# Two-layer decoder: gated short convolution, then stick-breaking attention, with adaptive norms

A Trainium2 kernel in Tile, and a series of changes to it. Each change is traced through the code, then its result is given.

Activations stay transposed, 1024 channels as eight 128-partition tiles and 1024 tokens along the free dimension, and float32 operands are split into `float32r` high and low parts so that a projection takes three TensorE matmuls per weight tile. In the first layer the `j == 0` projections start from gain-scaled inputs `xh`/`xl`, and `late` applies `rbc_a` and a shift bias to them afterwards; the other columns use the fully normalised rows `nh`/`nl`. Staging tiles, `nh`/`nl` and later `x1h`/`x1l` share the 16 slots of tag `xk`, half-row temporaries share the ten slots of tag `s`, and first-layer projections rotate through the PSUM tags `mm`, `z` and `tr`. The second layer projects pairs of heads, builds the stick-breaking products with a VectorE scan over sigmoids, and spills gated outputs to DRAM before the last projection and norm. Tracked reads and writes order the engines; a tile takes its slot at its first write and returns it after its last access.

## The reference

~~~python
import math
import jax, jax.numpy as jnp
from jax import lax
import numpy as np
D_MODEL = 1024
BATCH = 1
SEQ = 1024
DEPTH = 2
N_A = max(1, DEPTH // 2)
N_B = DEPTH - N_A
D_CONV = D_MODEL
CONV_K = 3
N_HEADS = 16
HEAD_DIM = D_MODEL // N_HEADS
D_ATTN = N_HEADS * HEAD_DIM
Q_BLOCK = 128
EPS = 1e-6
kernel_name = "yoco_shortconv_stickbreaking_adaln"
def rmsnorm(x, g):
    xf = x.astype(jnp.float32)
    y = xf * lax.rsqrt(jnp.mean(xf * xf, axis=-1, keepdims=True) + EPS)
    return (y * g.astype(jnp.float32)).astype(x.dtype)
def modulation(c, w, b, n):
    m = jax.nn.silu(c) @ w + b
    return jnp.split(m, n, axis=-1)
def modulated_norm(x, g, shift, scale):
    return rmsnorm(x, g) * (1.0 + scale[:, None, :]) + shift[:, None, :]
def causal_dwconv(u, w):
    return lax.conv_general_dilated(
        u, w[:, None, :].astype(u.dtype), window_strides=(1,),
        padding=[(CONV_K - 1, 0)], dimension_numbers=("NWC", "WIO", "NWC"),
        feature_group_count=u.shape[-1])
def short_conv_layer(x, c, mod_w, mod_b, norm_g, w_in, conv_w, w_out):
    shift, scale, gate = modulation(c, mod_w, mod_b, 3)
    h = modulated_norm(x, norm_g, shift, scale)
    proj = h @ w_in
    b_gate, c_gate, u, z = jnp.split(proj, 4, axis=-1)
    y = b_gate * causal_dwconv(c_gate * u, conv_w)
    y = y * jax.nn.silu(z)
    return x + gate[:, None, :] * (y @ w_out)
def stick_breaking_attention(q, k, v):
    seq = q.shape[2]
    inv_sqrt_d = 1.0 / math.sqrt(q.shape[-1])
    outs = []
    for i in range(seq // Q_BLOCK):
        q0 = i * Q_BLOCK
        kend = q0 + Q_BLOCK
        qb = q[:, :, q0:kend].astype(jnp.float32)
        kb = k[:, :, :kend].astype(jnp.float32)
        vb = v[:, :, :kend]
        z = jnp.einsum('bhqd,bhkd->bhqk', qb, kb) * inv_sqrt_d
        qpos = q0 + jnp.arange(Q_BLOCK)[:, None]
        kpos = jnp.arange(kend)[None, :]
        mask = kpos < qpos
        log_beta = jax.nn.log_sigmoid(z)
        log_1m_beta = jnp.where(mask, log_beta - z, 0.0)
        suffix = lax.cumsum(log_1m_beta, axis=3, reverse=True) - log_1m_beta
        a = jnp.where(mask, jnp.exp(log_beta + suffix), 0.0)
        outs.append(jnp.einsum('bhqk,bhkd->bhqd', a.astype(vb.dtype), vb))
    return jnp.concatenate(outs, axis=2)
def split_heads(t):
    b, s, _ = t.shape
    return t.reshape(b, s, N_HEADS, HEAD_DIM).transpose(0, 2, 1, 3)
def stick_breaking_layer(x, c, k, v, mod_w, mod_b, norm_g, w_qz, w_out):
    shift, scale, gate = modulation(c, mod_w, mod_b, 3)
    h = modulated_norm(x, norm_g, shift, scale)
    proj = h @ w_qz
    q, z = jnp.split(proj, 2, axis=-1)
    o = stick_breaking_attention(split_heads(q), k, v)
    b, _, s, _ = o.shape
    o = o.transpose(0, 2, 1, 3).reshape(b, s, D_ATTN)
    o = o * jax.nn.silu(z)
    return x + gate[:, None, :] * (o @ w_out)
def setup_inputs(seed: int = 0) -> dict:
    key = jax.random.key(seed)
    ks = jax.random.split(key, 20)
    D = D_MODEL
    nrm = lambda k, shape, s: jax.random.normal(k, shape, jnp.float32) * s
    return {
        "x": nrm(ks[0], (BATCH, SEQ, D), 1.0),
        "c": nrm(ks[1], (BATCH, D), 1.0),
        "a_mod_w": nrm(ks[2], (N_A, D, 3 * D), 0.02),
        "a_mod_b": nrm(ks[3], (N_A, 3 * D), 0.01),
        "a_norm_g": 1.0 + nrm(ks[4], (N_A, D), 0.02),
        "a_w_in": nrm(ks[5], (N_A, D, 4 * D_CONV), D ** -0.5),
        "a_conv_w": nrm(ks[6], (N_A, CONV_K, D_CONV), CONV_K ** -0.5),
        "a_w_out": nrm(ks[7], (N_A, D_CONV, D), D_CONV ** -0.5),
        "kv_mod_w": nrm(ks[8], (D, 2 * D), 0.02),
        "kv_mod_b": nrm(ks[9], (2 * D,), 0.01),
        "kv_norm_g": 1.0 + nrm(ks[10], (D,), 0.02),
        "w_kv": nrm(ks[11], (D, 2 * D_ATTN), D ** -0.5),
        "b_mod_w": nrm(ks[12], (N_B, D, 3 * D), 0.02),
        "b_mod_b": nrm(ks[13], (N_B, 3 * D), 0.01),
        "b_norm_g": 1.0 + nrm(ks[14], (N_B, D), 0.02),
        "b_w_qz": nrm(ks[15], (N_B, D, 2 * D_ATTN), D ** -0.5),
        "b_w_out": nrm(ks[16], (N_B, D_ATTN, D), D_ATTN ** -0.5),
        "final_norm_g": 1.0 + nrm(ks[17], (D,), 0.02),
    }
def reference(x, c, a_mod_w, a_mod_b, a_norm_g, a_w_in, a_conv_w, a_w_out,
              kv_mod_w, kv_mod_b, kv_norm_g, w_kv,
              b_mod_w, b_mod_b, b_norm_g, b_w_qz, b_w_out, final_norm_g):
    k = v = None
    for layer in range(DEPTH):
        if layer < N_A:
            x = short_conv_layer(x, c, a_mod_w[layer], a_mod_b[layer], a_norm_g[layer],
                                 a_w_in[layer], a_conv_w[layer], a_w_out[layer])
        else:
            if layer == N_A:
                kv_shift, kv_scale = modulation(c, kv_mod_w, kv_mod_b, 2)
                hkv = modulated_norm(x, kv_norm_g, kv_shift, kv_scale)
                k_flat, v_flat = jnp.split(hkv @ w_kv, 2, axis=-1)
                k, v = split_heads(k_flat), split_heads(v_flat)
            j = layer - N_A
            x = stick_breaking_layer(x, c, k, v, b_mod_w[j], b_mod_b[j], b_norm_g[j],
                                     b_w_qz[j], b_w_out[j])
    return rmsnorm(x, final_norm_g)
_drawn_inputs = setup_inputs
def setup_inputs(seed=0):
    import zlib
    import numpy as np
    out = dict(_drawn_inputs(seed))
    spreads = {}
    factors = {'a_mod_b': 3.91,
     'a_norm_g': 3.72,
     'kv_mod_b': 8.0,
     'kv_norm_g': 8.0,
     'b_mod_b': 8.0,
     'b_norm_g': 8.0,
     'final_norm_g': 2.885}
    for name, (base, spread) in spreads.items():
        noise = np.random.default_rng([zlib.crc32(name.encode()), seed]).standard_normal(out[name].shape)
        drawn = base * np.exp(spread * noise) if base else spread * noise
        out[name] = __import__('jax').numpy.asarray(drawn.astype(out[name].dtype))
    for name, factor in factors.items():
        out[name] = (out[name] * factor).astype(out[name].dtype)
    return out
~~~

## The kernel

This version passes the check below.

~~~python
import math
from contextlib import ExitStack
import concourse.bass as bass
import concourse.tile as tile
from concourse import mybir
from concourse._compat import with_exitstack
from concourse.masks import make_identity, make_upper_triangular
F32 = mybir.dt.float32
F32R = mybir.dt.float32r
AF = mybir.ActivationFunctionType
ALU = mybir.AluOpType
AX = mybir.AxisListType.X
P = 128
D = 1024
T = 1024
KT = D // P
HALF = 512
NH = T // HALF
DH = 64
NPAIR = 8
EPS = 1e-6
NSFX = 5
SPILL = NPAIR - 2
EARLY = 4
WARM = (6, 6, 3)
WARM_X = 8
REST = (0, 0, 4, 0, 0, 0, 0, 0)
CHUNKS = ((0, 512), (512, 768), (768, 1024))
C_C, C_AB, C_KVB, C_BB, C_AG, C_KVG, C_BG, C_FG, C_CW = 0, 8, 32, 48, 72, 80, 88, 96, 104
@with_exitstack
def decoder_kernel(ctx, tc, vecs, xT, a_mod, kv_mod, b_mod, w_in, w_out_a, w_kv, w_qz, w_out_b, outT):
    nc = tc.nc
    PSUM = bass.MemoryType.PSUM
    const = ctx.enter_context(tc.tile_pool(name="const", bufs=1))
    wpool = ctx.enter_context(tc.tile_pool(name="wpool", bufs=1))
    xk = ctx.enter_context(tc.tile_pool(name="xk", bufs=16))
    dram = ctx.enter_context(tc.tile_pool(name="dram", bufs=1, space=bass.MemoryType.DRAM))
    psum = ctx.enter_context(tc.tile_pool(name="psum", bufs=1, space=PSUM))
    PS_BUFS = {"mm": 2, "z": 2, "tr": 2, "o": 2}
    seq = [0]
    def ps_tile(tag):
        return psum.tile([P, HALF], F32, name=f"ps_{tag}", tag=tag, bufs=PS_BUFS[tag])
    def ps_any():
        tags = ("mm", "z", "tr")
        seq[0] += 1
        return ps_tile(tags[seq[0] % len(tags)])
    vec = const.tile([P, 128], F32, name="vec")
    nc.sync.dma_start(vec, vecs)
    ident = const.tile([P, P], F32, name="ident")
    make_identity(nc, ident)
    floor = const.tile([P, HALF + P], F32, name="floor")
    nc.gpsimd.memset(floor[:, :HALF], 0.0)
    make_upper_triangular(nc, floor[:, HALF:])
    minus = const.tile([P, 1], F32, name="minus")
    nc.gpsimd.memset(minus, -1.0)
    cs = const.tile([P, 8], F32, name="cs")
    nc.scalar.activation(cs, vec[:, C_C:C_C + 8], AF.Sigmoid)
    nc.vector.tensor_mul(cs, cs, vec[:, C_C:C_C + 8])
    one = const.tile([P, 1], F32, name="one")
    nc.gpsimd.memset(one, 1.0)
    x1_dram = dram.tile([KT, P, T], F32, name="x1_dram")
    og_dram = [dram.tile([NPAIR, P, T], F32, name=f"og_{part}") for part in ("hi", "lo")]
    def raw_tile():
        return wpool.tile([P, KT * P], F32, name="raw", tag="raw", bufs=3)
    def sum_groups(out, src):
        n = src.shape[1] // P
        for c0 in range(0, n, 4):
            w = min(4, n - c0)
            ps = ps_tile("o")
            for i in range(w):
                nc.tensor.transpose(ps[:, i * P:(i + 1) * P], src[:, (c0 + i) * P:(c0 + i + 1) * P], ident)
            nc.vector.tensor_reduce(out[:, c0:c0 + w], ps[:, :w * P].rearrange("p (n k) -> p n k", k=P), AX, ALU.add)
            yield slice(c0, c0 + w)
    def column_sums(out, src):
        for _ in sum_groups(out, src):
            pass
    def column_totals(terms, n):
        ps = ps_tile("o")[:, :n]
        for k, (src, factor) in enumerate(terms):
            for i in range(n):
                nc.tensor.matmul(ps[:, i:i + 1], lhsT=src[:, i * P:(i + 1) * P], rhs=factor,
                                 start=(k == 0 and i == 0), stop=(k == len(terms) - 1 and i == n - 1))
        return ps
    def gemv(w, part, stage=None):
        acc = tmp.tile([P, D], F32, name="gacc", tag="gacc", bufs=1)
        width = D if stage else HALF
        for kt in range(KT):
            for c0 in range(0, D, width):
                raw = stage() if stage else tmp.tile([P, HALF], F32, name="graw", tag="graw", bufs=3)
                nc.sync.dma_start(raw, w[kt * P:(kt + 1) * P, part * D + c0:part * D + c0 + width])
                sl = slice(c0, c0 + width)
                if kt == 0:
                    nc.vector.tensor_scalar(acc[:, sl], raw, cs[:, 0:1], None, op0=ALU.mult)
                else:
                    nc.vector.scalar_tensor_tensor(acc[:, sl], raw, cs[:, kt:kt + 1], acc[:, sl],
                                                   op0=ALU.mult, op1=ALU.add)
        return acc
    def warm(src, n):
        for _ in range(n):
            nc.tensor.matmul(ps_tile("z")[:, :P], lhsT=src[:, :P], rhs=src[:, :P], start=True, stop=True)
    def mod_vec(w, part, bias_col, name, stage=None, gain_col=None):
        acc = gemv(w, part, stage)
        s = const.tile([P, 8], F32, name="gsum", tag="gsum", bufs=2)
        v = const.tile([P, 8], F32, name=name)
        b0 = bias_col + 8 * part
        for c in sum_groups(s, acc):
            nc.vector.tensor_add(v[:, c], s[:, c], vec[:, b0 + c.start:b0 + c.stop])
            if gain_col is not None:
                nc.vector.scalar_tensor_tensor(v[:, c], v[:, c], 1.0, vec[:, gain_col + c.start:gain_col + c.stop],
                                               op0=ALU.add, op1=ALU.mult)
        return v
    def split(hi, lo, full, lo_eng):
        nc.scalar.activation(hi, full, AF.Copy)
        lo_eng.tensor_tensor(lo, full, hi.bitcast(F32), op=ALU.subtract)
    def load_weights(src, gain=None, hi_tag="whi", lo_tag="wlo", pool=None, bufs=2, stage=None, shift=None):
        raw = (stage or raw_tile)()
        nc.sync.dma_start(raw, src)
        hi = (pool or wpool).tile([P, KT * P], F32R, name="whi", tag=hi_tag, bufs=bufs)
        lo = (pool or wpool).tile([P, KT * P], F32R, name="wlo", tag=lo_tag, bufs=bufs)
        terms = raw if gain is None else scaled(raw, gain, shift)
        split(hi, lo, raw, nc.gpsimd)
        return terms, hi, lo
    def scaled(raw, gain, shift):
        terms = shift_terms(raw, shift)
        raw3 = raw.rearrange("p (k n) -> p k n", k=KT)
        nc.vector.tensor_tensor(raw3, raw3, gain.unsqueeze(2).broadcast_to([P, KT, P]), op=ALU.mult)
        return terms
    def shift_terms(raw, shift):
        acc = const.tile([P, P], F32, name="bacc", tag="bacc", bufs=3)
        nc.vector.tensor_scalar(acc, raw[:, 0:P], shift[:, 0:1], None, op0=ALU.mult)
        for kt in range(1, KT):
            nc.vector.scalar_tensor_tensor(
                acc, raw[:, kt * P:(kt + 1) * P], shift[:, kt:kt + 1], acc, op0=ALU.mult, op1=ALU.add)
        return acc
    def shift_bias(acc, tag):
        bias = const.tile([P, 1], F32, name="bias", tag="bias", bufs=8)
        ps = ps_tile(tag)
        nc.tensor.transpose(ps[:, :P], acc, ident)
        nc.vector.tensor_reduce(bias, ps[:, :P], AX, ALU.add)
        return bias
    def linear(ps, w, ah, al, sl, kts=range(KT)):
        hi, lo = w
        for kt in kts:
            wh, wl = hi[:, kt * P:(kt + 1) * P], lo[:, kt * P:(kt + 1) * P]
            nc.tensor.matmul(ps, lhsT=wh, rhs=ah[kt][:, sl], start=(kt == kts[0]), stop=False)
            nc.tensor.matmul(ps, lhsT=wh, rhs=al[kt][:, sl], start=False, stop=False)
            nc.tensor.matmul(ps, lhsT=wl, rhs=ah[kt][:, sl], start=False, stop=(kt == kts[-1]))
    def rms_columns(ssq, lo_t=0, hi_t=T, more=None, total=None):
        n = (hi_t - lo_t) // P
        v = const.tile([P, 8], F32, name="rv", tag="rv", bufs=2)[:, :n]
        y = const.tile([P, 8], F32, name="ry", tag="ry", bufs=2)[:, :n]
        t = const.tile([P, 8], F32, name="rt", tag="rt", bufs=2)[:, :n]
        if total is not None:
            pass
        elif more is None:
            column_sums(v, ssq[:, lo_t:hi_t])
            total = v
        else:
            total = column_totals([(ssq[:, lo_t:hi_t], one), (more, one)], n)
        nc.vector.tensor_scalar(v, total, 1.0 / D, EPS, op0=ALU.mult, op1=ALU.add)
        I32 = mybir.dt.int32
        nc.vector.tensor_scalar(t.bitcast(I32), v.bitcast(I32), 1, None, op0=ALU.arith_shift_right)
        nc.vector.tensor_scalar(y.bitcast(I32), t.bitcast(I32), -1.0, float(0x5F3759DF), op0=ALU.mult, op1=ALU.add)
        for _ in range(3):
            nc.vector.tensor_mul(t, y, y)
            nc.vector.scalar_tensor_tensor(t, t, -0.5, v, op0=ALU.mult, op1=ALU.mult)
            nc.vector.scalar_tensor_tensor(y, t, 1.5, y, op0=ALU.add, op1=ALU.mult)
        return y
    def row_block(y, c0, w):
        pb = ps_tile("o")
        for i in range(w):
            nc.tensor.transpose(pb[:, i * P:(i + 1) * P], y[:, c0 + i:c0 + i + 1].broadcast_to([P, P]), ident)
        return pb[:, :w * P]
    def rms_rows(y, rbc, lo_t=0, hi_t=T):
        n = (hi_t - lo_t) // P
        for c0 in range(0, n, 4):
            w = min(4, n - c0)
            nc.vector.tensor_copy(rbc[:, lo_t + c0 * P:lo_t + (c0 + w) * P], row_block(y, c0, w))
    def rms_scale(ssq, rbc, lo_t=0, hi_t=T):
        rms_rows(rms_columns(ssq, lo_t, hi_t), rbc, lo_t, hi_t)
    def halves():
        return [slice(h * HALF, (h + 1) * HALF) for h in range(NH)]
    papw = ExitStack()
    yk = papw.enter_context(tc.tile_pool(name="yk", bufs=16))
    tmp = papw.enter_context(tc.tile_pool(name="tmpa", bufs=1))
    def stile():
        return tmp.tile([P, HALF], F32, name="s", tag="s", bufs=10)
    rbc_a = const.tile([P, T], F32, name="rbc", tag="rbc", bufs=1)
    def ytile():
        return xk.tile([P, T], F32, name="stage", tag="xk")
    M_B, M_C, M_U, M_Z = 0, 1, 2, 3
    def gain_half(c, out):
        acc = tmp.tile([P, HALF], F32, name="hacc", tag="graw", bufs=3)
        cols = slice(D + c * HALF, D + (c + 1) * HALF)
        for kt in range(0, KT, 2):
            raw = ytile()
            nc.sync.dma_start(raw.rearrange("p (k n) -> p k n", k=2),
                              a_mod[kt * P:(kt + 2) * P, cols].rearrange("(k p) n -> p k n", p=P))
            for k, sl in enumerate(halves()):
                if kt + k == 0:
                    nc.vector.tensor_scalar(acc, raw[:, sl], cs[:, 0:1], None, op0=ALU.mult)
                else:
                    nc.vector.scalar_tensor_tensor(acc, raw[:, sl], cs[:, kt + k:kt + k + 1], acc,
                                                   op0=ALU.mult, op1=ALU.add)
            if c == 0 and kt // 2 < len(WARM):
                warm(raw, WARM[kt // 2])
            if kt + 2 < KT:
                yield
        column_sums(out, acc)
        b0 = C_AB + KT + 4 * c
        nc.vector.tensor_add(out, out, vec[:, b0:b0 + 4])
        nc.vector.scalar_tensor_tensor(out, out, 1.0, vec[:, C_AG + 4 * c:C_AG + 4 * c + 4], op0=ALU.add, op1=ALU.mult)
        yield
    gain_a = [const.tile([P, 4], F32, name=f"gain_a{c}") for c in range(2)]
    for _ in gain_half(0, gain_a[0]):
        pass
    rest = gain_half(1, gain_a[1])
    first = {M_C: load_weights(w_in[M_C * KT], stage=ytile)}
    xh, xl = [], []
    ssq = ps_tile("o")[:, :KT]
    for kt in range(KT):
        xr = ytile()
        nc.sync.dma_start(xr, xT[kt * P:(kt + 1) * P, :])
        if kt == 0:
            warm(xr, WARM_X)
        h = yk.tile([P, T], F32R, name="xh", tag="yk")
        l = yk.tile([P, T], F32R, name="xl", tag="yk")
        for sl in halves() if kt < 2 else (slice(0, T),):
            g = gain_a[kt // 4][:, kt % 4:kt % 4 + 1]
            nc.scalar.activation(h[:, sl], xr[:, sl], AF.Copy, scale=g)
            nc.vector.scalar_tensor_tensor(l[:, sl], xr[:, sl], g, h[:, sl].bitcast(F32), op0=ALU.mult, op1=ALU.subtract)
        xh.append(h)
        xl.append(l)
        if kt == 0:
            first[M_U] = load_weights(w_in[M_U * KT], stage=ytile)
        nc.scalar.activation(xr, xr, AF.Square)
        with tc.high_priority():
            for i in range(KT):
                nc.tensor.matmul(ssq[:, i:i + 1], lhsT=xr[:, i * P:(i + 1) * P], rhs=one,
                                 start=(kt == 0 and i == 0), stop=(kt == KT - 1 and i == KT - 1))
        if kt == 3:
            raw_b = ytile()
            nc.sync.dma_start(raw_b, w_in[M_B * KT])
        for _ in range(REST[kt]):
            next(rest)
        if kt == 3:
            hi_b, lo_b = (tmp.tile([P, 2 + T], F32R, name="wb", tag="v", bufs=2)[:, :T] for _ in range(2))
            split(hi_b, lo_b, raw_b, nc.gpsimd)
            first[M_B] = raw_b, hi_b, lo_b
    def lin(w):
        out = []
        for sl in halves():
            ps = ps_any()
            linear(ps, w, xh, xl, sl)
            out.append(ps)
        return out
    for m in (M_C, M_U):
        pss = lin(first[m][1:])
        first[m] = first[m][0], [stile() for _ in pss]
        for s, ps in zip(first[m][1], pss):
            nc.scalar.activation(s, ps, AF.Copy)
    with tc.high_priority():
        y_a = rms_columns(None, total=ssq)
        shift_a = mod_vec(a_mod, 0, C_AB, "shift_a", ytile)
        rms_rows(y_a, rbc_a)
    first[M_B] = first[M_B][0], lin(first[M_B][1:])
    def modulated(x, gain, rms, shift, hi, lo):
        nc.vector.scalar_tensor_tensor(x, x, gain, rms, op0=ALU.mult, op1=ALU.mult)
        nc.scalar.activation(hi, x, AF.Identity, bias=shift)
        nc.vector.scalar_tensor_tensor(lo, x, shift, hi.bitcast(F32), op0=ALU.add, op1=ALU.subtract)
    nh = [xk.tile([P, T], F32R, name="nh", tag="xk") for _ in range(KT)]
    nl = [xk.tile([P, T], F32R, name="nl", tag="xk") for _ in range(KT)]
    with tc.high_priority():
        for sl in halves():
            for kt in range(KT):
                x = stile()
                nc.sync.dma_start(x, xT[kt * P:(kt + 1) * P, sl])
                modulated(x, gain_a[kt // 4][:, kt % 4:kt % 4 + 1], rbc_a[:, sl], shift_a[:, kt:kt + 1],
                          nh[kt][:, sl], nl[kt][:, sl])
    PARTS = [("gate_a", a_mod, 2, C_AB, None), ("shift_kv", kv_mod, 0, C_KVB, None),
             ("gain_kv", kv_mod, 1, C_KVB, C_KVG), ("shift_b", b_mod, 0, C_BB, None),
             ("gain_b", b_mod, 1, C_BB, C_BG), ("gate_b", b_mod, 2, C_BB, None)]
    mods = {}
    def late(m):
        if m in first:
            raw, pss = first[m]
        else:
            w = load_weights(w_in[m * KT])
            raw, pss = w[0], lin(w[1:])
        out = []
        bias = shift_bias(shift_terms(raw, shift_a), "o")
        for sl, ps in zip(halves(), pss):
            s = ps if m in (M_C, M_U) else stile()
            nc.vector.tensor_mul(s, ps, rbc_a[:, sl])
            nc.scalar.activation(s, s, AF.Identity, bias=bias)
            out.append(s)
        return out
    def proj(m, j):
        if j == 0:
            return late(m)
        w = load_weights(w_in[m * KT + j])[1:]
        out = []
        for sl in halves():
            ps = ps_any()
            linear(ps, w, nh, nl, sl)
            out.append(ps)
        return out
    yh, yl = [], []
    for j in range(KT):
        def cw(i):
            c0 = C_CW + i * KT + j
            return vec[:, c0:c0 + 1]
        v = tmp.tile([P, 2 + T], F32, name="v", tag="v", bufs=2)
        nc.vector.memset(v[:, 0:2], 0.0)
        yh_j = yk.tile([P, T], F32R, name="yh", tag="yk")
        yl_j = yk.tile([P, T], F32R, name="yl", tag="yk")
        sc = proj(M_C, j)
        if j > 0:
            for h, ps in enumerate(sc):
                sc[h] = stile()
                nc.scalar.activation(sc[h], ps, AF.Copy)
        su = proj(M_U, j)
        if j == 0:
            ready = proj(M_B, 0), proj(M_Z, 0)
        cvs = []
        for h in range(NH):
            o = h * HALF
            nc.vector.tensor_mul(v[:, 2 + o:2 + o + HALF], su[h], sc[h])
            cv = stile()
            nc.scalar.activation(cv, v[:, 2 + o:2 + o + HALF], AF.Copy, scale=cw(2))
            nc.vector.scalar_tensor_tensor(cv, v[:, 1 + o:1 + o + HALF], cw(1), cv, op0=ALU.mult, op1=ALU.add)
            nc.vector.scalar_tensor_tensor(cv, v[:, o:o + HALF], cw(0), cv, op0=ALU.mult, op1=ALU.add)
            cvs.append(cv)
        sb = ready[0] if j == 0 else proj(M_B, j)
        for h in range(NH):
            nc.vector.tensor_mul(cvs[h], sb[h], cvs[h])
        sz = ready[1] if j == 0 else proj(M_Z, j)
        for h, sl in enumerate(halves()):
            sg = stile()
            nc.scalar.activation(sg, sz[h], AF.Sigmoid)
            nc.vector.tensor_mul(sg, sz[h], sg)
            nc.gpsimd.tensor_tensor(sg, sg, cvs[h], op=ALU.mult)
            split(yh_j[:, sl], yl_j[:, sl], sg, nc.gpsimd)
        yh.append(yh_j)
        yl.append(yl_j)
        if 2 <= j < 2 + len(PARTS):
            name, w, part, bcol, gcol = PARTS[j - 2]
            mods[name] = mod_vec(w, part, bcol, name, gain_col=gcol)
    rbc_b = const.tile([P, T], F32, name="rbc", tag="rbc", bufs=1)
    x1h = [xk.tile([P, T], F32R, name="x1h", tag="xk") for _ in range(KT)]
    x1l = [xk.tile([P, T], F32R, name="x1l", tag="xk") for _ in range(KT)]
    for sl in halves():
        ssq1 = tmp.tile([P, HALF], F32, name="ssq1", tag="graw", bufs=3)
        xs = []
        for j in range(KT):
            w = load_weights(w_out_a[j])[1:]
            xr = stile()
            xs.append(xr)
            nc.sync.dma_start(xr, xT[j * P:(j + 1) * P, sl])
            ps = ps_any()
            linear(ps, w, yh, yl, sl)
            nc.vector.scalar_tensor_tensor(xr, ps, mods["gate_a"][:, j:j + 1], xr, op0=ALU.mult, op1=ALU.add)
            nc.sync.dma_start(x1_dram[j, :, sl], xr)
            if j == 0:
                nc.scalar.activation(ssq1, xr, AF.Square)
            else:
                sq = tmp.tile([P, HALF], F32, name="sq1", tag="graw", bufs=3)
                nc.scalar.activation(sq, xr, AF.Square)
                nc.vector.tensor_add(ssq1, ssq1, sq)
        rms_scale(ssq1, rbc_b[:, sl], 0, HALF)
        for kt, x in enumerate(xs):
            nc.vector.tensor_mul(x, x, rbc_b[:, sl])
            split(x1h[kt][:, sl], x1l[kt][:, sl], x, nc.vector if sl.start and kt % 2 else nc.gpsimd)
        if sl.start == 0:
            def first_raw(raw, w, m):
                nc.sync.dma_start(raw, w)
                return raw, scaled(raw, mods["gain_" + m], mods["shift_" + m])
            firsts = [
                first_raw(tmp.tile([P, D], F32, name="raw1", tag="gacc", bufs=1), w_kv[0], "kv"),
                first_raw(tmp.tile([P, 2 + T], F32, name="raw1", tag="v", bufs=2)[:, :T], w_qz[0], "b"),
                first_raw(raw_tile(), w_kv[NPAIR], "kv")]
    def parts(raw, pool=wpool, tags=("whi", "wlo"), bufs=2):
        hi, lo = (pool.tile([P, KT * P], F32R, name=n, tag=t, bufs=bufs) for n, t in zip(("whi", "wlo"), tags))
        split(hi, lo, raw, nc.gpsimd)
        return hi, lo
    first_w = [parts(raw) for raw, _ in firsts[:2]]
    papw.close()
    att = ctx.enter_context(tc.tile_pool(name="att", bufs=1, reuse_waits="tile"))
    sfx = [att.tile([P, T + 1], F32, name=f"sfx{i}") for i in range(NSFX)]
    for t in sfx:
        nc.vector.memset(t[:, T:], 1.0)
    nrow = [0]
    vt = att.tile([P, 1 + HALF], F32, name="vt")
    def next_sfx():
        nrow[0] += 1
        return sfx[nrow[0] % NSFX]
    def prepared(src, gain, shift):
        terms, hi, lo = load_weights(src, gain, shift=shift)
        return with_bias((hi, lo), terms)
    def with_bias(w, terms):
        bias = []
        def late():
            if not bias:
                bias.append(shift_bias(terms, "mm"))
            return bias[0]
        return w, late
    def projected(w, sl, ps_get=lambda: ps_tile("mm")):
        ps = ps_get()
        linear(ps, w, x1h, x1l, sl)
        return ps
    def half(a):
        return slice(a * DH, (a + 1) * DH)
    def project_qkv(p):
        def qk_tile(name):
            return att.tile([P, T], F32R, name=name, tag="qk", bufs=10)
        def move(dst, src):
            nc.sync.dma_start(dst.bitcast(F32), src.bitcast(F32))
        def evacuate(src, bias, hi, lo):
            bias = bias()
            nc.scalar.activation(hi, src, AF.Identity, bias=bias)
            nc.vector.scalar_tensor_tensor(lo, src, bias, hi.bitcast(F32), op0=ALU.add, op1=ALU.subtract)
        A, B = half(0), half(1)
        kl = [qk_tile("kl") for _ in range(2)]
        kh = [qk_tile("kh") for _ in range(2)]
        def keys(sl, t, bias):
            evacuate(t, bias, kh[0][:, sl], kl[0][:, sl])
            for k in (kh, kl):
                move(k[1][A, sl], k[0][B, sl])
                move(k[1][B, sl], k[0][B, sl])
                move(k[0][B, sl], k[0][A, sl])
        qq = [qk_tile("qq") for _ in range(2)]
        def queries(sl, t, bias):
            ql = att.tile([P, HALF], F32, name="ql", tag="pt", bufs=2).bitcast(F32R)
            evacuate(t, bias, qq[0][:, sl], ql)
            move(qq[1][B, sl], qq[0][B, sl])
            move(qq[1][A, sl], ql[B])
            move(qq[0][B, sl], ql[A])
        vv = []
        def values(sl, src, bias):
            if sl.start == 0:
                nc.gpsimd.memset(vt[:, :1], 0.0)
            else:
                nc.gpsimd.tensor_copy(vt[:, :1], vt[:, HALF:])
            nc.scalar.activation(vt[:, 1:], src, AF.Identity, bias=bias())
            t = att.tile([P, HALF], F32, name="dv", tag="pt", bufs=2)
            nc.gpsimd.tensor_tensor(t, vt[:, :HALF], vt[:, 1:], op=ALU.subtract)
            ps = ps_tile("tr")
            for i in range(4):
                nc.tensor.transpose(ps[:, i * P:(i + 1) * P], t[:, i * P:(i + 1) * P], ident)
            v = att.tile([P, 4, 4, DH], F32R, name="vv", tag="vv", bufs=4)
            src = ps.rearrange("p (b a d) -> p b a d", b=4, a=2)
            nc.scalar.activation(v[:, :, 0::3, :], src, AF.Copy)
            nc.vector.tensor_tensor(v[:, :, 1:3, :], src, v[:, :, 0::3, :].bitcast(F32), op=ALU.subtract)
            vv.append(v)
        if p == 0:
            first_w.append(parts(firsts[2][0], att, ("vv", "vv"), 4))
            (kw, kb), (qw, qb), (vw, vb) = (with_bias(w, terms) for w, (_, terms) in zip(first_w, firsts))
            for sl in halves():
                keys(sl, projected(kw, sl, ps_any), kb)
                queries(sl, projected(qw, sl, ps_any), qb)
                values(sl, projected(vw, sl, ps_any), vb)
        else:
            kw, kb = prepared(w_kv[p], mods["gain_kv"], mods["shift_kv"])
            for sl in halves():
                keys(sl, projected(kw, sl), kb)
            qw, qb = prepared(w_qz[p], mods["gain_b"], mods["shift_b"])
            for sl in halves():
                queries(sl, projected(qw, sl), qb)
            vw, vb = prepared(w_kv[NPAIR + p], mods["gain_kv"], mods["shift_kv"])
            for sl in halves():
                values(sl, projected(vw, sl), vb)
        return [(kh[a], kl[a], qq[a]) for a in range(2)], vv
    SC = 1.0 / math.sqrt(DH)
    def attention(p, heads, vv):
        o = att.tile([P, T], F32, name="o", tag="o", bufs=2)
        for a in range(2):
            kh, kl, qq = heads[a]
            own, oth = half(a), half(1 - a)
            for g in range(4):
                if g % 2 == 0:
                    ops = ps_tile("o")
                ocol = (g % 2) * 2 * P
                first = True
                sf = [next_sfx() for _ in range(2)]
                for c in reversed(range(g // 2 + 1)):
                    c0 = c * HALF
                    rows = []
                    for r in range(2):
                        i = 2 * g + r
                        n = (i + 1) * P
                        w = min(HALF, n - c0)
                        qs = slice(i * P, (i + 1) * P)
                        zps = ps_tile("z")
                        nc.tensor.matmul(zps[:, :w], lhsT=qq[:, qs], rhs=kh[:, c0:c0 + w], start=True, stop=False)
                        nc.tensor.matmul(zps[:, :w], lhsT=qq[:, qs], rhs=kl[:, c0:c0 + w], start=False, stop=True)
                        s0 = T - n + c0
                        om = sf[r][:, s0:s0 + w]
                        nc.scalar.activation(om, zps[:, :w], AF.Sigmoid, scale=-SC)
                        rev = om[:, ::-1]
                        z0 = HALF + P - w if s0 + w == T else 0
                        nc.vector.tensor_tensor_scan(rev, rev, floor[:, z0:z0 + w][:, ::-1], sf[r][:, s0 + w:s0 + w + 1],
                                                     op0=ALU.mult, op1=ALU.max)
                        rows.append(om)
                    for jp in reversed(range(2 * c, min(2 * c + 2, g + 1))):
                        last = jp == g
                        w = 384 if last else 512
                        tp = ps_tile("tr")
                        blocks = [(2 * jp, 0), (2 * jp, 1)] + ([(2 * jp + 1, 1)] if last else [(2 * jp + 1, 0), (2 * jp + 1, 1)])
                        for s, (jb, r) in enumerate(blocks):
                            nc.tensor.transpose(tp[:, s * P:(s + 1) * P], rows[r][:, jb * P - c0:(jb + 1) * P - c0], ident)
                        ah = att.tile([P, HALF], F32R, name="ah", tag="ah", bufs=2)
                        al = att.tile([P, HALF], F32R, name="al", tag="al", bufs=2)
                        nc.scalar.activation(ah[:, :w], tp[:, :w], AF.Identity, bias=minus)
                        nc.vector.scalar_tensor_tensor(al[:, :w], tp[:, :w], -1.0, ah[:, :w].bitcast(F32),
                                                       op0=ALU.add, op1=ALU.subtract)
                        for jj in range(2):
                            jb = 2 * jp + jj
                            vs = vv[jb // 4][:, jb % 4, 2 * a:2 * a + 2, :].rearrange("p a d -> p (a d)")
                            if last and jj == 1:
                                rs, cols = slice(2 * P, 3 * P), slice(ocol + P, ocol + 2 * P)
                            else:
                                rs, cols = slice(jj * 2 * P, (jj + 1) * 2 * P), slice(ocol, ocol + 2 * P)
                            end = jp == 0 and jj == 1
                            nc.tensor.matmul(ops[:, cols], lhsT=vs, rhs=ah[:, rs], start=first, stop=False)
                            nc.tensor.matmul(ops[:, cols], lhsT=vs, rhs=al[:, rs], start=False, stop=end)
                            first = False
                if g % 2 == 1:
                    sl = slice((g // 2) * HALF, (g // 2 + 1) * HALF)
                    nc.scalar.activation(o[own, sl], ops[oth, :], AF.Copy)
                    nc.vector.tensor_add(o[own, sl], ops[own, :], o[own, sl])
        return o
    def silu_z(p):
        w, bias = prepared(w_qz[NPAIR + p], mods["gain_b"], mods["shift_b"])
        out = []
        for sl in halves():
            ps = projected(w, sl)
            t = att.tile([P, HALF], F32, name="sgb", tag="sz", bufs=3)
            nc.scalar.activation(t, ps, AF.Sigmoid, bias=bias())
            nc.vector.scalar_tensor_tensor(t, ps, bias(), t, op0=ALU.add, op1=ALU.mult)
            out.append((sl, t))
        return out
    def gate(p, o, pts):
        for sl, t in pts:
            nc.gpsimd.tensor_tensor(o[:, sl], o[:, sl], t, op=ALU.mult)
    cur = project_qkv(0)
    for p in range(NPAIR):
        o = attention(p, *cur)
        if p + 1 < NPAIR:
            sz = silu_z(p)
            gate(p, o, sz)
            if p < SPILL:
                for sl, t in sz:
                    nc.scalar.activation(t.bitcast(F32R), o[:, sl], AF.Copy)
                    nc.gpsimd.tensor_tensor(o[:, sl].bitcast(F32R), o[:, sl], t, op=ALU.subtract)
                    nc.sync.dma_start(og_dram[0][p, :, sl], t)
                    nc.sync.dma_start(og_dram[1][p, :, sl], o[:, sl])
            else:
                o_before = o
            cur = project_qkv(p + 1)
    sz = silu_z(NPAIR - 1)
    def og_split(full):
        h = xk.tile([P, T], F32R, name="oh", tag="xk")
        l = xk.tile([P, T], F32R, name="ol", tag="xk")
        split(h, l, full, nc.vector)
        oh.append(h)
        ol.append(l)
    def residual(j):
        x2 = att.tile([P, T], F32, name="x2", tag="qk", bufs=10)
        nc.sync.dma_start(x2, x1_dram[j])
        return x2
    def add_out(x2, j, sl, w, kts):
        ps = ps_any()[:, :sl.stop - sl.start]
        linear(ps, w, oh, ol, sl, kts)
        nc.vector.scalar_tensor_tensor(x2[:, sl], ps, mods["gate_b"][:, j:j + 1], x2[:, sl], op0=ALU.mult, op1=ALU.add)
    oh, ol = [], []
    ws = [load_weights(w_out_b[0])[1:]]
    for p in range(SPILL):
        for parts, src, name in ((oh, og_dram[0], "oh"), (ol, og_dram[1], "ol")):
            t = xk.tile([P, T], F32R, name=name, tag="xk")
            nc.sync.dma_start(t.bitcast(F32), src[p])
            parts.append(t)
    x2 = []
    for j in range(EARLY):
        if j > 0:
            ws.append(load_weights(w_out_b[j])[1:])
        x2.append(residual(j))
        for sl in halves():
            add_out(x2[j], j, sl, ws[j], range(SPILL))
    og_split(o_before)
    gate(NPAIR - 1, o, sz)
    og_split(o)
    last_w = {kt: load_weights(w_out_b[:, :, kt * P:(kt + 1) * P].rearrange("j p n -> p j n"))[1:]
              for kt in range(SPILL, KT)}
    ssq2 = att.tile([P, T], F32, name="ssq2", tag="o", bufs=2)
    rbc_c = const.tile([P, T], F32, name="rbc", tag="rbc", bufs=1)
    def squares(j, sl, keep=False):
        sq = None
        if j == 0:
            nc.scalar.activation(ssq2[:, sl], x2[j][:, sl], AF.Square)
        else:
            sq = att.tile([P, HALF], F32, name="sq2", tag="sz", bufs=3)[:, :sl.stop - sl.start]
            nc.scalar.activation(sq, x2[j][:, sl], AF.Square)
            if not keep:
                nc.vector.tensor_add(ssq2[:, sl], ssq2[:, sl], sq)
        nc.scalar.activation(x2[j][:, sl], x2[j][:, sl], AF.Copy, scale=vec[:, C_FG + j:C_FG + j + 1])
        return sq
    for j in range(EARLY):
        for sl in halves():
            ps = ps_any()
            k = slice(j * P, (j + 1) * P)
            for kt in range(SPILL, KT):
                hi, lo = last_w[kt]
                nc.tensor.matmul(ps, lhsT=hi[:, k], rhs=oh[kt][:, sl], start=(kt == SPILL), stop=False)
                nc.tensor.matmul(ps, lhsT=hi[:, k], rhs=ol[kt][:, sl], start=False, stop=False)
                nc.tensor.matmul(ps, lhsT=lo[:, k], rhs=oh[kt][:, sl], start=False, stop=(kt == KT - 1))
            nc.vector.scalar_tensor_tensor(x2[j][:, sl], ps, mods["gate_b"][:, j:j + 1], x2[j][:, sl],
                                           op0=ALU.mult, op1=ALU.add)
            squares(j, sl)
    def finish(sl):
        rms_scale(ssq2, rbc_c, sl.start, sl.stop)
        for j in range(KT):
            eng = nc.vector if j % 3 == 2 else nc.gpsimd
            eng.tensor_tensor(x2[j][:, sl], x2[j][:, sl], rbc_c[:, sl], op=ALU.mult)
            nc.sync.dma_start(outT[j * P:(j + 1) * P, sl], x2[j][:, sl])
    def finish_last(sl, sq):
        w = sl.stop - sl.start
        scale = row_block(rms_columns(ssq2, sl.start, sl.stop, sq), 0, w // P)
        for j in range(0, KT, 2):
            out = att.tile([P, 2, w], F32, name="out", tag=("ah", "al")[j // 2 % 2], bufs=2)
            for i in range(2):
                nc.vector.tensor_tensor(out[:, i], x2[j + i][:, sl], scale, op=ALU.mult)
            nc.sync.dma_start(outT[j * P:(j + 2) * P, sl].rearrange("(j p) t -> p j t", p=P), out)
    ws = {}
    for c, (a, b) in enumerate(CHUNKS):
        sl = slice(a, b)
        for j in range(EARLY, KT):
            if c == 0:
                ws[j] = load_weights(w_out_b[j], None, "vv", "vv", att, 4)[1:] if j >= KT - 2 else load_weights(w_out_b[j])[1:]
                x2.append(residual(j))
            add_out(x2[j], j, sl, ws[j], range(KT))
            sq = squares(j, sl, c == len(CHUNKS) - 1 and j == KT - 1)
        if c < len(CHUNKS) - 1:
            finish(sl)
        else:
            finish_last(sl, sq)
def kernel(**inputs):
    import numpy as np
    import concourse.bacc as bacc
    from concourse.bass_utils import run_bass_kernel_spmd
    g = {k: np.asarray(v) for k, v in inputs.items()}
    def cols(v):
        return v.reshape(-1, P).T
    def tiles(w):
        n = w.shape[1]
        return np.ascontiguousarray(w.reshape(KT, P, n // P, P).transpose(2, 1, 0, 3)).reshape(n // P, P, KT * P)
    vecs = np.concatenate([
        cols(g["c"]), cols(g["a_mod_b"]), cols(g["kv_mod_b"]), cols(g["b_mod_b"]), cols(g["a_norm_g"]),
        cols(g["kv_norm_g"]), cols(g["b_norm_g"]), cols(g["final_norm_g"]), cols(g["a_conv_w"]),
    ], axis=1)
    arrays = {
        "vecs": np.ascontiguousarray(vecs),
        "xT": np.ascontiguousarray(g["x"][0].T),
        "a_mod": np.ascontiguousarray(g["a_mod_w"][0]),
        "kv_mod": np.ascontiguousarray(g["kv_mod_w"]),
        "b_mod": np.ascontiguousarray(g["b_mod_w"][0]),
        "w_in": tiles(g["a_w_in"][0]),
        "w_out_a": tiles(g["a_w_out"][0]),
        "w_kv": tiles(g["w_kv"]),
        "w_qz": tiles(g["b_w_qz"][0]),
        "w_out_b": tiles(g["b_w_out"][0]),
    }
    nc = bacc.Bacc("TRN2", target_bir_lowering=False, num_devices=1)
    args = [nc.dram_tensor(k, a.shape, mybir.dt.from_np(a.dtype), kind="ExternalInput").ap()
            for k, a in arrays.items()]
    out = nc.dram_tensor("outT", (D, T), F32, kind="ExternalOutput").ap()
    with tile.TileContext(nc, schedule_with_timeline_sim=True) as tc:
        decoder_kernel(tc, *args, out)
    r = run_bass_kernel_spmd(nc, [arrays], core_ids=[0])
    return np.ascontiguousarray(r.results[0]["outT"].T)[None]
~~~

## The check

Each version is built for the chip and then run in the instruction-level simulator with its race detector on. The run must end, and the outputs must be finite and agree with the reference within bounds. A version can fail by a data race (a PSUM bank conflict among them), a semaphore race, a deadlock, NaN or inf, wrong values, a read of memory that it has not written, or a refusal by the build. The simulator fills memory that was never written with NaN and refuses most reads of bytes that still belong to an earlier tile. Tile gives a tile its slot at its first write; tiles of one tag take their slots in the order in which the code first writes them, while other ready work may be reordered; a deadlock over slots is found when the kernel is built.

## Change 1, to the kernel above

~~~diff
--- before.py
+++ after.py
@@ -38,6 +38,7 @@
     psum = ctx.enter_context(tc.tile_pool(name="psum", bufs=1, space=PSUM))
     PS_BUFS = {"mm": 2, "z": 2, "tr": 2, "o": 2}
     seq = [0]
+    last = {}
     def ps_tile(tag):
         return psum.tile([P, HALF], F32, name=f"ps_{tag}", tag=tag, bufs=PS_BUFS[tag])
     def ps_any():
@@ -169,7 +170,7 @@
     def row_block(y, c0, w):
         pb = ps_tile("o")
         for i in range(w):
-            nc.tensor.transpose(pb[:, i * P:(i + 1) * P], y[:, c0 + i:c0 + i + 1].broadcast_to([P, P]), ident)
+            last["pe"] = nc.tensor.transpose(pb[:, i * P:(i + 1) * P], y[:, c0 + i:c0 + i + 1].broadcast_to([P, P]), ident)
         return pb[:, :w * P]
     def rms_rows(y, rbc, lo_t=0, hi_t=T):
         n = (hi_t - lo_t) // P
@@ -263,20 +264,24 @@
         y_a = rms_columns(None, total=ssq)
         shift_a = mod_vec(a_mod, 0, C_AB, "shift_a", ytile)
         rms_rows(y_a, rbc_a)
+    spread = last["pe"]
     first[M_B] = first[M_B][0], lin(first[M_B][1:])
     def modulated(x, gain, rms, shift, hi, lo):
         nc.vector.scalar_tensor_tensor(x, x, gain, rms, op0=ALU.mult, op1=ALU.mult)
         nc.scalar.activation(hi, x, AF.Identity, bias=shift)
-        nc.vector.scalar_tensor_tensor(lo, x, shift, hi.bitcast(F32), op0=ALU.add, op1=ALU.subtract)
+        last["row"] = nc.vector.scalar_tensor_tensor(lo, x, shift, hi.bitcast(F32), op0=ALU.add, op1=ALU.subtract)
     nh = [xk.tile([P, T], F32R, name="nh", tag="xk") for _ in range(KT)]
     nl = [xk.tile([P, T], F32R, name="nl", tag="xk") for _ in range(KT)]
     with tc.high_priority():
         for sl in halves():
             for kt in range(KT):
                 x = stile()
-                nc.sync.dma_start(x, xT[kt * P:(kt + 1) * P, sl])
+                last["load"] = nc.sync.dma_start(x, xT[kt * P:(kt + 1) * P, sl])
                 modulated(x, gain_a[kt // 4][:, kt % 4:kt % 4 + 1], rbc_a[:, sl], shift_a[:, kt:kt + 1],
                           nh[kt][:, sl], nl[kt][:, sl])
+            if sl.start == 0:
+                first_rows = last["row"]
+    last_rows, last_load = last["row"], last["load"]
     PARTS = [("gate_a", a_mod, 2, C_AB, None), ("shift_kv", kv_mod, 0, C_KVB, None),
              ("gain_kv", kv_mod, 1, C_KVB, C_KVG), ("shift_b", b_mod, 0, C_BB, None),
              ("gain_b", b_mod, 1, C_BB, C_BG), ("gate_b", b_mod, 2, C_BB, None)]
@@ -345,7 +350,8 @@
         yl.append(yl_j)
         if 2 <= j < 2 + len(PARTS):
             name, w, part, bcol, gcol = PARTS[j - 2]
-            mods[name] = mod_vec(w, part, bcol, name, gain_col=gcol)
+            with tc.issue_after(last_load.ins), tc.issue_after(last_rows.ins):
+                mods[name] = mod_vec(w, part, bcol, name, gain_col=gcol)
     rbc_b = const.tile([P, T], F32, name="rbc", tag="rbc", bufs=1)
     x1h = [xk.tile([P, T], F32R, name="x1h", tag="xk") for _ in range(KT)]
     x1l = [xk.tile([P, T], F32R, name="x1l", tag="xk") for _ in range(KT)]
~~~

The change keeps handles to the last `xT` load and the last `modulated` row, and issues each `mod_vec` of the `j` loop behind both with `tc.issue_after`. Two things are to be checked: whether `last_load` and `last_rows` can be reached without anything that `mod_vec` produces or releases, and whether each `mods` entry is still complete before its first reader uses it.

`last_load` fills a tile of tag `s`, and `last_rows` writes `nl[7]`. Four of the ten `s` slots hold the `M_C` and `M_U` copies; the 16 row inputs take turns in the other six, each freed by its own `modulated`. `nh` and `nl` need all 16 `xk` slots, three of which hold the `raw` tiles of `M_C`, `M_U` and `M_B`. Their remaining readers are the `shift_terms` calls in `late` at `j == 0`, which need `shift_a` and one of three `bacc` slots and stand outside the new `with`. The guarded `mod_vec` calls begin at `j == 2` and fill `graw`, `gacc`, `gsum`, tag `o` and their own `const` tile. No row takes a slot from these, so both handles are reached.

`tc.issue_after` adds edges to the block's SP and VectorE instructions and removes none. `sum_groups` covers eight columns as two groups of four, and both groups write `v[:, c]`. The six `PARTS` are traced at `j` 2 to 7, before the `gate_a` multiply and `scaled`, whose reads depend on those writes. Every entry is complete when read.

Verdict: it passes the check.

Result: the version passed the check.

## Change 2, on top of change 1

~~~diff
--- before.py
+++ after.py
@@ -291,12 +291,19 @@
             raw, pss = first[m]
         else:
             w = load_weights(w_in[m * KT])
-            raw, pss = w[0], lin(w[1:])
+            with tc.issue_after(spread.ins):
+                raw, pss = w[0], lin(w[1:])
         out = []
-        bias = shift_bias(shift_terms(raw, shift_a), "o")
+        bias = const.tile([P, 1], F32, name="bias", tag="bias", bufs=8)
+        pb = ps_tile("o")[:, :1]
+        for kt in range(KT):
+            nc.tensor.matmul(pb, lhsT=raw[:, kt * P:(kt + 1) * P], rhs=shift_a[:, kt:kt + 1],
+                             start=(kt == 0), stop=(kt == KT - 1))
+        nc.vector.tensor_copy(bias, pb)
         for sl, ps in zip(halves(), pss):
             s = ps if m in (M_C, M_U) else stile()
-            nc.vector.tensor_mul(s, ps, rbc_a[:, sl])
+            with tc.issue_after(first_rows.ins):
+                nc.vector.tensor_mul(s, ps, rbc_a[:, sl])
             nc.scalar.activation(s, s, AF.Identity, bias=bias)
             out.append(s)
         return out
~~~

The change computes the `late` bias with eight accumulating matmuls against `shift_a`, and issues the `M_Z` projection after `spread` and the `rbc_a` multiplies after `first_rows`. Two things are to be checked: whether the `start`/`stop` flags over `pb` sum `raw` times `shift_a` over all `kt`, and whether `first_rows` can be reached while the tiles awaiting those multiplies hold their `s` and PSUM slots.

Each of the eight matmuls contracts 128 partitions of `raw[:, kt * P:(kt + 1) * P]` with `shift_a[:, kt:kt + 1]` into one column of `pb`, whose tile fills a bank of tag `o`. Only `kt == 0` carries `start`. The Trainium skill, page "PSUM — Partial Sum Buffer", says that the first matmul clears the written bits and overwrites, and that later ones add where the bit is set. `pb` ends as the sum over partitions and all `kt`.

`first_rows` writes `nl[7][:, 0:512]`, so it needs all 16 `xk` slots, three of them under the `raw` tiles of `M_C`, `M_U` and `M_B`. Their remaining readers are these TensorE matmuls, outside both `issue_after` blocks, as is the copy that frees `pb`.

The waiting multiplies hold four of ten `s` slots, leaving six for row inputs, each freed by its own row. `M_B` and `M_Z` hold two `tr`, one `mm` and one `z` bank, while rows use no PSUM. Their `s` outputs are first written after all 16 row inputs. `first_rows` is reached, and the multiplies follow.

Verdict: it passes the check.

Result: the version passed the check.

## Change 3, on top of change 2

~~~diff
--- before.py
+++ after.py
@@ -294,12 +294,8 @@
             with tc.issue_after(spread.ins):
                 raw, pss = w[0], lin(w[1:])
         out = []
-        bias = const.tile([P, 1], F32, name="bias", tag="bias", bufs=8)
-        pb = ps_tile("o")[:, :1]
-        for kt in range(KT):
-            nc.tensor.matmul(pb, lhsT=raw[:, kt * P:(kt + 1) * P], rhs=shift_a[:, kt:kt + 1],
-                             start=(kt == 0), stop=(kt == KT - 1))
-        nc.vector.tensor_copy(bias, pb)
+        with tc.issue_after(last_rows.ins):
+            bias = shift_bias(shift_terms(raw, shift_a), "o")
         for sl, ps in zip(halves(), pss):
             s = ps if m in (M_C, M_U) else stile()
             with tc.issue_after(first_rows.ins):
~~~

The change replaces the matmul bias in `late` with `shift_bias(shift_terms(raw, shift_a), "o")`, issued after `last_rows`. Two things are to be checked: whether `shift_bias` yields the same per-column sum of `raw` times `shift_a` as the matmuls it replaces, and whether every `xk` slot that `nh` and `nl` need before `last_rows` is released without a vector instruction queued behind it.

`shift_terms` builds `acc[p, n]` as the sum over `kt` of `raw[p, kt * P + n]` times `shift[p, kt]`, in eight VectorE instructions. `shift_bias` transposes `acc` and reduces along the free dimension, so `bias[n]` is the sum over `p` and `kt`, the quantity the matmuls gave. The value holds.

`nh` and `nl` are 16 tiles and tag `xk` has 16 slots. Three slots hold the `raw` tiles of `M_C`, `M_U` and `M_B`, taken from `ytile()`. A slot returns only after every access of its tile, and the access still to come is `shift_terms`. The rows first-write `nh[0]`, `nl[0]`, `nh[1]` and so on. The 13 free slots serve `nh[0]` to `nh[6]` and `nl[0]` to `nl[5]`; `nl[6]` finds none.

`nh[7]` and `nl[7]` come after `nl[6]`, and `last_rows` writes `nl[7]`, so it cannot issue. `with tc.issue_after(last_rows.ins):` puts every `shift_terms` instruction behind it, so no `raw` is released and `nl[6]` never gets a slot. The wait is closed and the build deadlocks.

Verdict: it deadlocks.

Result: the version deadlocked.

~~~text
DeadlockException: Deadlock detected!
Tile nl_580 (needed by I-616, InstTensorScalarPtr from kernel.py::272) is waiting for a slot of tag 'xk' of pool 'xk' (bufs=16); all of that tag's slots are held by nh_566, nh_567, nh_568, nh_569, nh_570, nh_571, nh_572, nl_574, nl_575, nl_576, nl_577, nl_578, nl_579, stage_156, stage_187, stage_274.
Tile v_1074 (needed by I-1075, InstMemset from kernel.py::322) is waiting for a slot of tag 'v' (without tag= or offset=, a tile's tag is its name) of pool 'tmpa' (bufs=2); all of that tag's slots are held by v_662, v_818.
Tile graw_1340 (needed by I-1341, InstDMACopy from kernel.py::91) is waiting for a slot of tag 'graw' (without tag= or offset=, a tile's tag is its name) of pool 'tmpa' (bufs=3); all of that tag's slots are held by graw_1331, graw_1334, graw_1337.
[cut]
~~~

## Change 4, on top of change 2

~~~diff
--- before.py
+++ after.py
@@ -118,7 +118,11 @@
         nc.sync.dma_start(raw, src)
         hi = (pool or wpool).tile([P, KT * P], F32R, name="whi", tag=hi_tag, bufs=bufs)
         lo = (pool or wpool).tile([P, KT * P], F32R, name="wlo", tag=lo_tag, bufs=bufs)
-        terms = raw if gain is None else scaled(raw, gain, shift)
+        if gain is None:
+            terms = raw
+        else:
+            with tc.issue_after(last["x1"].ins):
+                terms = scaled(raw, gain, shift)
         split(hi, lo, raw, nc.gpsimd)
         return terms, hi, lo
     def scaled(raw, gain, shift):
@@ -185,7 +189,7 @@
     yk = papw.enter_context(tc.tile_pool(name="yk", bufs=16))
     tmp = papw.enter_context(tc.tile_pool(name="tmpa", bufs=1))
     def stile():
-        return tmp.tile([P, HALF], F32, name="s", tag="s", bufs=10)
+        return tmp.tile([P, HALF], F32, name="s", tag="s", bufs=11)
     rbc_a = const.tile([P, T], F32, name="rbc", tag="rbc", bufs=1)
     def ytile():
         return xk.tile([P, T], F32, name="stage", tag="xk")
@@ -294,12 +298,8 @@
             with tc.issue_after(spread.ins):
                 raw, pss = w[0], lin(w[1:])
         out = []
-        bias = const.tile([P, 1], F32, name="bias", tag="bias", bufs=8)
-        pb = ps_tile("o")[:, :1]
-        for kt in range(KT):
-            nc.tensor.matmul(pb, lhsT=raw[:, kt * P:(kt + 1) * P], rhs=shift_a[:, kt:kt + 1],
-                             start=(kt == 0), stop=(kt == KT - 1))
-        nc.vector.tensor_copy(bias, pb)
+        with tc.issue_after(last_rows.ins):
+            bias = shift_bias(shift_terms(raw, shift_a), "o")
         for sl, ps in zip(halves(), pss):
             s = ps if m in (M_C, M_U) else stile()
             with tc.issue_after(first_rows.ins):
@@ -359,7 +359,6 @@
             name, w, part, bcol, gcol = PARTS[j - 2]
             with tc.issue_after(last_load.ins), tc.issue_after(last_rows.ins):
                 mods[name] = mod_vec(w, part, bcol, name, gain_col=gcol)
-    rbc_b = const.tile([P, T], F32, name="rbc", tag="rbc", bufs=1)
     x1h = [xk.tile([P, T], F32R, name="x1h", tag="xk") for _ in range(KT)]
     x1l = [xk.tile([P, T], F32R, name="x1l", tag="xk") for _ in range(KT)]
     for sl in halves():
@@ -379,11 +378,14 @@
             else:
                 sq = tmp.tile([P, HALF], F32, name="sq1", tag="graw", bufs=3)
                 nc.scalar.activation(sq, xr, AF.Square)
-                nc.vector.tensor_add(ssq1, ssq1, sq)
-        rms_scale(ssq1, rbc_b[:, sl], 0, HALF)
-        for kt, x in enumerate(xs):
-            nc.vector.tensor_mul(x, x, rbc_b[:, sl])
-            split(x1h[kt][:, sl], x1l[kt][:, sl], x, nc.vector if sl.start and kt % 2 else nc.gpsimd)
+                if j < KT - 1:
+                    nc.vector.tensor_add(ssq1, ssq1, sq)
+        with tc.high_priority():
+            scale = row_block(rms_columns(ssq1, 0, HALF, sq), 0, 4)
+            for kt, x in enumerate(xs):
+                nc.vector.tensor_mul(x, x, scale)
+                nc.scalar.activation(x1h[kt][:, sl], x, AF.Copy)
+                last["x1"] = nc.vector.tensor_tensor(x1l[kt][:, sl], x, x1h[kt][:, sl].bitcast(F32), op=ALU.subtract)
         if sl.start == 0:
             def first_raw(raw, w, m):
                 nc.sync.dma_start(raw, w)
~~~

The change issues the `late` bias after `last_rows` and later `scaled` calls after `last["x1"]`, gives `s` eleven buffers, and normalises `x1` from a PSUM `scale` instead of `rbc_b`. Two things are to be checked: whether the `xk` slots holding `raw` can be freed before `last_rows` must run, and whether `ssq1` plus the final `sq` counts every `j` once.

The `raw` tiles of `M_C`, `M_U` and `M_B` come from `ytile()`, so they sit in three of the 16 `xk` slots. After their `split`, the accesses left are the VectorE reads of `shift_terms` in `late`, and `with tc.issue_after(last_rows.ins):` places each of these behind the low-part write of `nl[7][:, 512:1024]`. That write needs slots for all of `nh` and `nl`, which is 16 tiles. First writes alternate `nh[kt]`, `nl[kt]`, so 16 - 3 = 13 slots carry them through `nh[6]`, and `nl[6]` waits for one of the three. `nl[7]` comes after `nl[6]`, `last_rows` after `nl[7]`, `shift_terms` after `last_rows`, and the three slots after `shift_terms`. The circle is closed. The eleventh `s` buffer serves another tag.

`ssq1` takes the square for `j == 0` and adds `sq` for `j` 1 to 6. The `sq` of `j == 7` goes to `rms_columns` as `more`, and `column_totals` adds both, so each `j` counts once. That code and the guarded `scaled` calls lie past the stuck rows, so the build deadlocks over `xk` first.

Verdict: it deadlocks.

Result: the version deadlocked.

~~~text
DeadlockException: Deadlock detected!
Tile nl_580 (needed by I-616, InstTensorScalarPtr from kernel.py::276) is waiting for a slot of tag 'xk' of pool 'xk' (bufs=16); all of that tag's slots are held by nh_566, nh_567, nh_568, nh_569, nh_570, nh_571, nh_572, nl_574, nl_575, nl_576, nl_577, nl_578, nl_579, stage_156, stage_187, stage_274.
Tile v_1074 (needed by I-1075, InstMemset from kernel.py::326) is waiting for a slot of tag 'v' (without tag= or offset=, a tile's tag is its name) of pool 'tmpa' (bufs=2); all of that tag's slots are held by v_662, v_818.
Tile graw_1340 (needed by I-1341, InstDMACopy from kernel.py::91) is waiting for a slot of tag 'graw' (without tag= or offset=, a tile's tag is its name) of pool 'tmpa' (bufs=3); all of that tag's slots are held by graw_1331, graw_1334, graw_1337.
[cut]
~~~

## Change 5, to the kernel above

~~~diff
--- before.py
+++ after.py
@@ -38,6 +38,7 @@
     psum = ctx.enter_context(tc.tile_pool(name="psum", bufs=1, space=PSUM))
     PS_BUFS = {"mm": 2, "z": 2, "tr": 2, "o": 2}
     seq = [0]
+    last = {}
     def ps_tile(tag):
         return psum.tile([P, HALF], F32, name=f"ps_{tag}", tag=tag, bufs=PS_BUFS[tag])
     def ps_any():
@@ -117,7 +118,11 @@
         nc.sync.dma_start(raw, src)
         hi = (pool or wpool).tile([P, KT * P], F32R, name="whi", tag=hi_tag, bufs=bufs)
         lo = (pool or wpool).tile([P, KT * P], F32R, name="wlo", tag=lo_tag, bufs=bufs)
-        terms = raw if gain is None else scaled(raw, gain, shift)
+        if gain is None:
+            terms = raw
+        else:
+            with tc.issue_after(last["x1"].ins):
+                terms = scaled(raw, gain, shift)
         split(hi, lo, raw, nc.gpsimd)
         return terms, hi, lo
     def scaled(raw, gain, shift):
@@ -346,7 +351,6 @@
         if 2 <= j < 2 + len(PARTS):
             name, w, part, bcol, gcol = PARTS[j - 2]
             mods[name] = mod_vec(w, part, bcol, name, gain_col=gcol)
-    rbc_b = const.tile([P, T], F32, name="rbc", tag="rbc", bufs=1)
     x1h = [xk.tile([P, T], F32R, name="x1h", tag="xk") for _ in range(KT)]
     x1l = [xk.tile([P, T], F32R, name="x1l", tag="xk") for _ in range(KT)]
     for sl in halves():
@@ -366,11 +370,14 @@
             else:
                 sq = tmp.tile([P, HALF], F32, name="sq1", tag="graw", bufs=3)
                 nc.scalar.activation(sq, xr, AF.Square)
-                nc.vector.tensor_add(ssq1, ssq1, sq)
-        rms_scale(ssq1, rbc_b[:, sl], 0, HALF)
-        for kt, x in enumerate(xs):
-            nc.vector.tensor_mul(x, x, rbc_b[:, sl])
-            split(x1h[kt][:, sl], x1l[kt][:, sl], x, nc.vector if sl.start and kt % 2 else nc.gpsimd)
+                if j < KT - 1:
+                    nc.vector.tensor_add(ssq1, ssq1, sq)
+        with tc.high_priority():
+            scale = row_block(rms_columns(ssq1, 0, HALF, sq), 0, 4)
+            for kt, x in enumerate(xs):
+                nc.vector.tensor_mul(x, x, scale)
+                nc.scalar.activation(x1h[kt][:, sl], x, AF.Copy)
+                last["x1"] = nc.vector.tensor_tensor(x1l[kt][:, sl], x, x1h[kt][:, sl].bitcast(F32), op=ALU.subtract)
         if sl.start == 0:
             def first_raw(raw, w, m):
                 nc.sync.dma_start(raw, w)
~~~

The change normalises `x1` from a PSUM `scale` row instead of `rbc_b`, passes the last `sq` to `rms_columns` separately, splits on ScalarE and VectorE, and issues `scaled` in `load_weights` after `last["x1"]`. Two things are to be checked: whether `ssq1` and `sq` together count each `j` exactly once, and whether `last["x1"]` is set and reachable whenever `load_weights` receives a gain.

`ssq1` receives the square at `j == 0`, and `if j < KT - 1:` adds `sq` for `j` 1 to 6, seven terms. The eighth stays in `sq` and enters as `more`. `column_totals` issues 2 × 4 matmuls into one bank with `start` on the first alone; by the Trainium skill, page "PSUM — Partial Sum Buffer", that clears the bank's written bits, so the `ssq1` columns overwrite and the `sq` columns add. Each `j` counts once. `scale` is the only PSUM input of its `tensor_mul`.

`load_weights` receives a gain only through `prepared`, called in `silu_z` and in `project_qkv` for `p` above 0, all traced after the `x1` loop has set `last["x1"]`. The three `firsts` call `scaled` directly. The final handle writes `x1l[7][:, 512:1024]`. It needs `scale`, eight live `xs` of ten `s` slots, and `xk` slots that `nh` and `nl` free after their projections at `j == 7`. `firsts[2]` holds one of three `raw` slots; the `w_out_a` loads use the other two, before any `prepared`. Nothing here waits on a guarded `scaled`.

Verdict: it passes the check.

Result: the version passed the check.

## Change 6, on top of change 2

~~~diff
--- before.py
+++ after.py
@@ -276,12 +276,12 @@
         for sl in halves():
             for kt in range(KT):
                 x = stile()
-                last["load"] = nc.sync.dma_start(x, xT[kt * P:(kt + 1) * P, sl])
+                nc.sync.dma_start(x, xT[kt * P:(kt + 1) * P, sl])
                 modulated(x, gain_a[kt // 4][:, kt % 4:kt % 4 + 1], rbc_a[:, sl], shift_a[:, kt:kt + 1],
                           nh[kt][:, sl], nl[kt][:, sl])
             if sl.start == 0:
                 first_rows = last["row"]
-    last_rows, last_load = last["row"], last["load"]
+    last_rows = last["row"]
     PARTS = [("gate_a", a_mod, 2, C_AB, None), ("shift_kv", kv_mod, 0, C_KVB, None),
              ("gain_kv", kv_mod, 1, C_KVB, C_KVG), ("shift_b", b_mod, 0, C_BB, None),
              ("gain_b", b_mod, 1, C_BB, C_BG), ("gate_b", b_mod, 2, C_BB, None)]
@@ -294,12 +294,8 @@
             with tc.issue_after(spread.ins):
                 raw, pss = w[0], lin(w[1:])
         out = []
-        bias = const.tile([P, 1], F32, name="bias", tag="bias", bufs=8)
-        pb = ps_tile("o")[:, :1]
-        for kt in range(KT):
-            nc.tensor.matmul(pb, lhsT=raw[:, kt * P:(kt + 1) * P], rhs=shift_a[:, kt:kt + 1],
-                             start=(kt == 0), stop=(kt == KT - 1))
-        nc.vector.tensor_copy(bias, pb)
+        with tc.issue_after(last_rows.ins):
+            bias = shift_bias(shift_terms(raw, shift_a), "o")
         for sl, ps in zip(halves(), pss):
             s = ps if m in (M_C, M_U) else stile()
             with tc.issue_after(first_rows.ins):
@@ -357,7 +353,7 @@
         yl.append(yl_j)
         if 2 <= j < 2 + len(PARTS):
             name, w, part, bcol, gcol = PARTS[j - 2]
-            with tc.issue_after(last_load.ins), tc.issue_after(last_rows.ins):
+            with tc.issue_after(last_rows.ins):
                 mods[name] = mod_vec(w, part, bcol, name, gain_col=gcol)
     rbc_b = const.tile([P, T], F32, name="rbc", tag="rbc", bufs=1)
     x1h = [xk.tile([P, T], F32R, name="x1h", tag="xk") for _ in range(KT)]
~~~

The change computes the `late` bias with `shift_terms` and `shift_bias` after `last_rows`, and issues `mod_vec` in the `j` loop after `last_rows` alone, dropping `last_load`. Two things are to be checked: whether `mod_vec` loads, no longer ordered behind the `xT` loads, leave those loads free to proceed, and whether the rows up to `last_rows` get their `xk` slots independently of the `shift_terms` reads of `raw`.

The `mod_vec` loads of the `j` loop fill `graw`, three slots, and their VectorE readers stand behind `last_rows`; three loads can start and a fourth needs a slot. The `xT` loads fill tag `s`. Four of its ten slots hold the `M_C` and `M_U` copies, and six serve row inputs. The two tags share no slot, so the early `graw` loads leave the `xT` loads free.

The rows also need `xk`: 16 tiles of `nh` and `nl` for 16 slots, three of which hold the `raw` tiles of `M_C`, `M_U` and `M_B`. First writes alternate `nh[kt]` and `nl[kt]`, so 13 slots last through `nh[6]`, and `nl[6]` waits.

Those three slots return after `shift_terms` has read `raw`. Its VectorE instructions sit under `with tc.issue_after(last_rows.ins):`, and `last_rows` writes `nl[7]`, which takes its slot after `nl[6]`. So `nl[6]` waits for `shift_terms`, `shift_terms` for `last_rows`, and `last_rows` for `nl[6]`. The `graw` loads then stall too, because their readers follow `last_rows`, and the build finds a deadlock.

Verdict: it deadlocks.

Result: the version deadlocked.

~~~text
DeadlockException: Deadlock detected!
Tile graw_1340 (needed by I-1341, InstDMACopy from kernel.py::91) is waiting for a slot of tag 'graw' (without tag= or offset=, a tile's tag is its name) of pool 'tmpa' (bufs=3); all of that tag's slots are held by graw_1331, graw_1334, graw_1337.
Tile nl_580 (needed by I-616, InstTensorScalarPtr from kernel.py::272) is waiting for a slot of tag 'xk' of pool 'xk' (bufs=16); all of that tag's slots are held by nh_566, nh_567, nh_568, nh_569, nh_570, nh_571, nh_572, nl_574, nl_575, nl_576, nl_577, nl_578, nl_579, stage_156, stage_187, stage_274.
Tile v_1074 (needed by I-1075, InstMemset from kernel.py::322) is waiting for a slot of tag 'v' (without tag= or offset=, a tile's tag is its name) of pool 'tmpa' (bufs=2); all of that tag's slots are held by v_662, v_818.
[cut]
~~~
